# A change to a kernel

A Trainium2 kernel in Tile. Each change is traced through the code before it is run; then its result is given, and at the end why.

## The inputs

From the reference program:

~~~python
D_MODEL = 1024
BATCH = 1
SEQ = 256
DEPTH = 2
HEAD_DIM = 64
HEADS_A = 8
VDIM_A = 2 * HEAD_DIM
WIDTH_A = HEADS_A * VDIM_A
DILATED_GROUPS = ((128, 1), (512, 4), (2048, 16))
N_GROUPS_B = 3
HEADS_PER_GROUP_B = 4
HEADS_B = N_GROUPS_B * HEADS_PER_GROUP_B
WIDTH_B = HEADS_PER_GROUP_B * HEAD_DIM
D_FF = 4 * D_MODEL
ROPE_THETA = 500000.0
ROT_FRACTION = 4
Q_BLOCK = 128
EPS = 1e-6
NEG_INF = -1e30
Q_A_COLS = HEADS_A * 2 * HEAD_DIM
K_A_COLS = HEADS_A * 2 * HEAD_DIM
V_A_COLS = HEADS_A * VDIM_A
QKV_B_COLS = HEADS_B * HEAD_DIM
GATE_COLS = 2 * D_MODEL
IN_COLS = Q_A_COLS + K_A_COLS + V_A_COLS + 3 * QKV_B_COLS + GATE_COLS
IN_SPLITS = (
    Q_A_COLS,
    Q_A_COLS + K_A_COLS,
    Q_A_COLS + K_A_COLS + V_A_COLS,
    Q_A_COLS + K_A_COLS + V_A_COLS + QKV_B_COLS,
    Q_A_COLS + K_A_COLS + V_A_COLS + 2 * QKV_B_COLS,
    Q_A_COLS + K_A_COLS + V_A_COLS + 3 * QKV_B_COLS,
)
DEPTH_2 = 1
CTX_LEN = 256
GRID_W = 64
HY_WIDTH = 512
HY_BANDS = 16
def setup_inputs(seed=0):
    out = dict(first_inputs(seed))
    for name, value in second_inputs(seed + 1).items():
        if name != "x":
            out[name + "_2"] = value
    return out
def setup_inputs(seed=0):
    import zlib
    import numpy as np
    out = dict(_drawn_inputs(seed))
    spreads = {}
    factors = {'norm_mix_g': 6.361,
     'qk_gain_a': 8.0,
     'lambda_a': 5.119,
     'subln_g_a': 4.854,
     'qk_gain_b': 8.0,
     'gate_bias': 8.0,
     'norm2_post_2': 4.232,
     'hy_conv_b_2': 33.172,
     'hy_ffn_b1_2': 24.168,
     'hy_ffn_b2_2': 30.2,
     'hy_freq_2': 64.0,
     'rw_w_up_2': 2.823,
     'rw_ln_g_2': 50.43,
     'rw_ln_b_2': 200.0,
     'norm1_pre_2': 3.863,
     'norm1_post_2': 6.365,
     'hy_ffn_w1_2': 8.0,
     'hy_ffn_w2_2': 8.0,
     'hy_ffn_w3_2': 8.0,
     'rw_a0_2': 4.477,
     'rw_r_k_2': 2.817,
     'rw_k_k_2': 3.422}
    for name, (base, spread) in spreads.items():
        noise = np.random.default_rng([zlib.crc32(name.encode()), seed]).standard_normal(out[name].shape)
        drawn = base * np.exp(spread * noise) if base else spread * noise
        out[name] = jnp.asarray(drawn.astype(out[name].dtype))
    for name, factor in factors.items():
        out[name] = (out[name] * factor).astype(out[name].dtype)
    return out
~~~

## The kernel

This version passes the check below. Parts that the changes do not touch are left out, as marked.

~~~python
import math
from contextlib import ExitStack
import numpy as np
import concourse.bass as bass
import concourse.tile as tile
from concourse import mybir
from concourse.masks import make_identity
FT = mybir.dt.float32
FR = mybir.dt.float32r
I32 = mybir.dt.int32
AF = mybir.ActivationFunctionType
OP = mybir.AluOpType
AX = mybir.AxisListType
PSUM = bass.MemoryType.PSUM
D = 1024
S = 256
HA = 8
DH = 64
KT = D // 128
TWO_PI = 2.0 * math.pi
EPS = 1e-6
NPAIR = 13
PICKS = (0, 1, 4)
SLOTW = 1024
SPARE = 4
# ... lines 26 to 28 left out
    def __init__(self, v, tag):
        self.v, self.tag = v, tag
    def __getitem__(self, i):
        return self.v[i]
class Halves:
    def __init__(self, parts, per):
        self.parts, self.per = parts, per
    def __getitem__(self, i):
        p, k = i[0], i[1]
        if isinstance(k, slice):
            a, b = k.start, k.stop
            assert a // self.per == (b - 1) // self.per
            return self.parts[a // self.per][(p, slice(a % self.per, a % self.per + b - a)) + tuple(i[2:])]
        return self.parts[k // self.per][(p, k % self.per) + tuple(i[2:])]
class Stream:
    def __init__(self, g, chunks, rooms, ahead, whole):
        self.g, self.chunks, self.rooms, self.ahead = g, chunks, rooms, ahead
        self.retired = set()
        self.whole, self.used = whole, None
        self.raw = {}
        self.loaded = 0
        self.asides = [c for c, ch in enumerate(chunks) if not ch[3]]
        self.order = [(c, i) for c, ch in enumerate(chunks) if ch[3] for i in range(len(ch[3]))]
        self.split_pos = 0
        self.take_pos = 0
        self.parts = {}
    def pump_loads(self, most=-1):
        g = self.g
        while most and self.loaded < len(self.chunks) and self.rooms:
            key, ap, shape, _, _ = self.chunks[self.loaded]
            k, n = shape
            room = self.rooms.pop(0)
            t = (g.early if room == "wraw3" else g.wraw).tile([128, 2048], FT, name=room, tag=room)
            v = t[:, :k * n].rearrange("p (k n) -> p k n", k=k)
            g.nc.sync.dma_start(v, ap)
            self.raw[self.loaded] = v, room
            self.loaded += 1
            most -= 1
    def pump_splits(self):
        g = self.g
        nc = g.nc
        while self.split_pos < len(self.order) and self.split_pos < self.take_pos + self.ahead:
# ... lines 71 to 80 left out
            hl = g.wsp.tile([128, 2, 1024], FR, name="whl", tag="whl")
# ... lines 82 to 89 left out
    def free(self, c):
        room = self.raw.pop(c)[1]
        if room not in self.retired:
            self.rooms.append(room)
        self.pump_loads()
    def serve(self, upto):
        while self.asides and self.asides[0] < upto:
            c = self.asides.pop(0)
            self.chunks[c][4](self.raw[c][0])
            self.free(c)
# ... lines 100 to 114 left out
    def __init__(self, I, load):
        self.load = load
        self.aps = []
        for e in range(16):
            for n in ("exp_w1_2", "exp_w3_2"):
                w = I[n][0, e].rearrange("(k p) n -> k p n", p=128)
                self.aps += [w[k] for k in range(8)]
            w = I["exp_w2_2"][0, e].rearrange("(m p j) n -> m p (j n)", p=128, j=2)
            self.aps += [w[m] for m in range(8)]
        self.full, self.pos, self.back = [], 0, 0
    def more(self, rooms):
        for r in rooms:
            self.fill(r)
    def fill(self, room):
        if self.pos < len(self.aps):
            t = room[0]()
            self.load(t, self.aps[self.pos])
            self.full.append((t, room))
            self.pos += 1
        else:
            room[1]()
    def take(self):
        return self.full[0][0]
    def done(self):
        room = self.full.pop(0)[1]
        if self.back:
            self.back -= 1
            room[1]()
        else:
            self.fill(room)
def _linspace(a, b, n):
    f = np.float32
    step = (np.arange(n, dtype=f) / f(n - 1)).astype(f)
    o = (f(a) * (f(1) - step) + f(b) * step).astype(f)
    o[-1] = f(b)
    return o
# ... lines 151 to 185 left out
def vectors():
    v = [("c", "c", None, 8), ("c_2", "c_2", None, 8), ("c_ctx_2", "c_ctx_2", None, 8)]
    for l in range(2):
        v += [(f"ada_b{l}", "ada_b", l, 48), (f"g_mix{l}", "norm_mix_g", l, 8), (f"g_mlp{l}", "norm_mlp_g", l, 8),
              (f"gate_b{l}", "gate_bias", l, 16), (f"subln{l}", "subln_g_a", l, 1), (f"qka{l}", "qk_gain_a", l, 2),
              (f"qkb{l}", "qk_gain_b", l, 2)]
    for n, w in (("mod_b", 48), ("norm1_pre", 8), ("norm1_post", 8), ("norm2_pre", 8), ("norm2_post", 8), ("hy_conv_w", 36),
                 ("hy_conv_b", 12), ("hy_bias", 4), ("rw_mu", 28), ("rw_w0", 8), ("rw_a0", 8), ("rw_k_k", 4), ("rw_k_a", 4),
                 ("rw_r_k", 4), ("rw_ln_g", 4), ("rw_ln_b", 4), ("hy_ffn_b1", 1), ("hy_ffn_b2", 1), ("hy_freq", 1)):
        v.append((n, n + "_2", None, w))
    return v
def lay_out(inputs):
    arrays = dict(inputs)
    cols = []
    for _, n, part, w in vectors():
# ... lines 201 to 203 left out
        if a.shape[-1] == 64 and a.size == 64 * w:
            a = np.tile(a.reshape(w, 64), 2)
# ... lines 206 to 211 left out
def build(tc, I, out):
    nc = tc.nc
    with ExitStack() as es:
        g = Ctx()
        g.nc, g.tc = nc, tc
        g.cp = es.enter_context(tc.tile_pool(name="cp", bufs=1))
        g.wraw = es.enter_context(tc.tile_pool(name="wrawp", bufs=1))
        g.wsp = es.enter_context(tc.tile_pool(name="wspp", bufs=3))
        g.act = es.enter_context(tc.tile_pool(name="act", bufs=1))
        g.wk = es.enter_context(tc.tile_pool(name="wk", bufs=2))
        g.dram = es.enter_context(tc.tile_pool(name="dram", bufs=2, space=bass.MemoryType.DRAM))
        g.ps = es.enter_context(tc.tile_pool(name="ps", bufs=2, space=PSUM))
        early = es.enter_context(ExitStack())
        g.early = early.enter_context(tc.tile_pool(name="early", bufs=1))
        def late():
            early.close()
            return es.enter_context(tc.tile_pool(name="late", bufs=1))
        g.late = late
        _build(g, I, out)
def _build(g, I, out):
    nc, tc, cp, act, wk = g.nc, g.tc, g.cp, g.act, g.wk
    uid = [0]
    def pst(tag, dt=FT):
        uid[0] += 1
        return g.ps.tile([128, 512], dt, name=f"{tag}{uid[0]}", tag=tag, bufs={"mm": 3, "x": 4, "g": 1}[tag])
    def const(name, shape, dt=FT, pool=cp):
        return pool.tile(shape, dt, name=name, tag=name)
    class Pair:
        def __init__(self, tag, pool, width=2):
            self.tag, self.pool, self.width = tag, pool, width
            self.used, self.freed, self.tile, self.dt = set(), [0] * width, None, None
        def new(self, dt=FT):
            uid[0] += 1
            self.tile = self.pool.tile([128, self.width * SLOTW], dt, name=f"{self.tag}_{uid[0]}", tag=self.tag)
            self.dt = dt
            return self.tile
    pairs = [Pair(f"s{i}", act) for i in range(NPAIR)]
    clock = [0]
    def slot(name, shape, dt=FT, newest=False):
        n = int(np.prod(shape[1:]))
        assert n <= SLOTW, (name, shape)
        free = [(q.freed[h] if q.used else max(q.freed), i, h) for i, q in enumerate(pairs) for h in range(q.width)
                if h not in q.used and (not q.used or q.dt == dt)]
        halves = [f for f in free if pairs[f[1]].used]
        _, i, h = (max if newest else min)(halves if halves and sum(not q.used for q in pairs) <= SPARE else free)
        q = pairs[i]
        if not q.used:
            q.new(dt)
        q.used.add(h)
        v = q.tile[:shape[0], SLOTW * h:SLOTW * h + n]
        if len(shape) > 2:
            ax = "abcde"[:len(shape) - 1]
            v = v.rearrange(f"p ({' '.join(ax)}) -> p {' '.join(ax)}", **{a: d for a, d in zip(ax[1:], shape[2:])})
        return Slot(v, (q, h))
    def drop(*ts):
        for t in ts:
            q, h = t.tag
            q.used.remove(h)
            clock[0] += 1
            q.freed[h] = clock[0]
    SLOTS = {"t1": 5, "t2": 8, "small": 16}
    def wt(name, shape, dt=FT):
        uid[0] += 1
        n = int(np.prod(shape[1:]))
        tag = "small" if n <= 32 else "t1" if n <= 256 else "t2"
        assert n <= 516, (name, shape)
        return wk.tile(shape, dt, name=f"{name}_{uid[0]}", tag=tag, bufs=SLOTS[tag])
    def mm(*a, **k):
        nc.tensor.matmul(*a, **k)
    def mm3(o, wh, wl, xh, xl, start, stop, **kw):
        mm(o, wh, xh, start=start, stop=False, **kw)
        mm(o, wh, xl, start=False, stop=False, **kw)
        mm(o, wl, xh, start=False, stop=stop, **kw)
    def tall(w):
        return w.rearrange("(k p) n -> p k n", p=128)
    def by_tile(key, w, c0, c1):
        v = tall(w)
        return [(key, v[:, :, a:min(a + 256, c1)], (KT, min(a + 256, c1) - a),
                 [(0, KT, j, j + 128) for j in range(0, min(a + 256, c1) - a, 128)], None) for a in range(c0, c1, 256)]
    def by_rows(key, w, a, b):
        v = tall(w)
        step = 1024 // (b - a)
        return [(key, v[:, k0:k0 + 2 * step, a:b], (2 * step, b - a), [(k, k + step, 0, b - a) for k in (0, step)], None)
                for k0 in range(0, KT, 2 * step)]
    def by_fours(key, w):
        v = tall(w)
        return [(key, v[:, :, a:a + 512], (4, 512), [(0, 4, 0, 256), (0, 4, 256, 512)], None) for a in (0, 512)]
    mods = [const(f"mod{i}", [128, 48, 1 + i // 2]) for i in range(3)]
    def modulation(m, i):
# ... lines 301 to 303 left out
        def use(k):
            def f(w):
# ... lines 306 to 312 left out
                if k == 1:
                    st["a"] = g.early.tile([128, 512], FT, name=f"gacc{m}{i}", tag="gacc")
# ... lines 315 to 332 left out
    def among(main, asides):
        asides = [ch for a in asides for ch in modulation(*a)]
        out, n = [], 0
        for i, ch in enumerate(main):
            while n * len(main) < (i + 0.5) * len(asides):
                out.append(asides[n])
                n += 1
            out.append(ch)
        return out
# ... lines 342 to 355 left out
    def mlp_chunks(l):
        up = tall(I["w_mlp_up"][l])
        dn = I["w_mlp_down"][l].rearrange("(c k p) n -> c p k n", p=128, k=4)
        o = []
        for c in range(9):
            if c < 8:
                for a in range(512 * c, 512 * c + 512, 256):
                    o.append((("up", l), up[:, :, a:a + 256], (KT, 256), [(0, KT, 0, 128), (0, KT, 128, 256)], None))
            if c:
                for a in (0, 512):
                    o.append((("dn", l), dn[c - 1, :, :, a:a + 512], (4, 512), [(0, 4, 0, 256), (0, 4, 256, 512)], None))
        return o
# ... lines 368 to 383 left out
    ident = const("ident", [128, 128])
# ... lines 385 to 393 left out
    for name, _, _, w in vectors():
# ... lines 395 to 400 left out
        hs = [slot("mod0w", [128, 2, 512]) for _ in range(2)]
# ... lines 402 to 422 left out
    def cond(name, names):
        t = const(name, [128, KT, 32], pool=g.early)
        nc.vector.memset(t, 0.0)
        for i, n in enumerate(names):
            nc.scalar.activation(t[:, :, i:i + 1], col[n][:, :, None], AF.Silu)
        return t
    conds = [cond("cond1", ["c"]), cond("cond2", ["c_2", "c_ctx_2"])]
    def mod0_steps(n):
        for _ in range(n):
            hs = mod0w.pop(0)
            mod0.pop(0)[4]([hs[j // 2][:, j % 2] for j in range(4)])
            drop(*hs)
# ... lines 435 to 450 left out
    def whole_gains(l):
        for ab in "ab":
            for r in (0, 64):
                nc.vector.memset(col[f"qk{ab}{l}"][r:r + 16, :], 1.0)
# ... lines 455 to 466 left out
        nc.scalar.activation(cos_t, angr, AF.Sin, scale=0.5)
# ... lines 468 to 490 left out
        nc.vector.tensor_reduce(lams, lamp, axis=AX.X, op=OP.add)
# ... lines 492 to 502 left out
    def others():
# ... lines 504 to 520 left out
        yield
    def rsq(ss, scale, add):
        sh = list(ss.shape)
        u, y = wt("ru", sh), wt("ry", sh)
        nc.vector.tensor_scalar(u, ss, scale, add, op0=OP.mult, op1=OP.add)
        nc.gpsimd.tensor_tensor(y, u, nhalf[:sh[0]].to_broadcast(sh), op=OP.pow)
        return y
    class Sums:
        def __init__(self):
            self.p, self.n = pst("x"), 0
        def add2(self, x):
            sq = wt("sq", [128, 2, S])
            nc.scalar.activation(sq, x, AF.Square)
            for j in range(2):
                q = 32 * (self.n % 4)
                mm(self.p[q:q + 32, :S], ones[:, 0:32], sq[:, j], start=self.n < 4, stop=self.n >= 4)
                self.n += 1
        def rs(self, scale):
            part = wt("part", [128, S])
            nc.scalar.copy(part, self.p[:, :S])
            p = pst("x")
            for t in range(2):
                mm(p[:, t:t + 1], part[:, 128 * t:128 * t + 128], ones[:, 0:1], start=True, stop=True)
            return rsq(p[:, 0:2], scale / 32, EPS)
    def squares(x):
        ss = Sums()
        for k in range(0, KT, 2):
            ss.add2(x[:, k:k + 2])
        return ss
    def on_all(rs):
        p = pst("x")
        for t in range(2):
            dg = wt("dg", [128, 128])
            nc.vector.tensor_scalar(dg, ident, rs[:, t:t + 1], None, op0=OP.mult)
            mm(p[:, 128 * t:128 * t + 128], ones, dg, start=True, stop=True)
        return p[:, :S]
    def rms_bcast(x):
        return on_all(squares(x).rs(1.0 / D))
    def split(dst_h, dst_l, src):
        nc.scalar.copy(dst_h, src)
        nc.vector.tensor_sub(dst_l, src, dst_h.bitcast(FT))
    def halves(name, dt=FT):
        return Halves([slot(name, [128, 4, S], dt) for _ in range(2)], 4)
    def modulate(x, mul, add, exact=None, rs=None):
# ... lines 565 to 568 left out
        for k2 in range(0, KT, 2):
# ... lines 570 to 572 left out
            for k in range(2):
                m, a = mul[:, k2 + k:k2 + k + 1], add[:, k2 + k:k2 + k + 1]
                nc.scalar.activation(hH[:, k2 + k], xr[:, k], AF.Identity, scale=m, bias=a)
                if k < 0:
                    nc.scalar.activation(xn[:, k], xr[:, k], AF.Identity, scale=m, bias=a)
                else:
                    nc.vector.tensor_scalar(xn[:, k], xr[:, k], m, a, op0=OP.mult, op1=OP.add)
            nc.vector.tensor_sub(hL[:, k2:k2 + 2], xn, hH[:, k2:k2 + 2].bitcast(FT))
        return hH, hL
    def dropall(*hs):
        for h in hs:
            drop(*h.parts)
    def wst(key, xh, xl, nk, tiles, finish, per=1, outer=False, bank="mm"):
        for j0 in range(0, tiles, 2):
            p = pst(bank)
            nj = min(2, tiles - j0)
            if j0 == 0 and outer:
                w = [ws.piece(key) for _ in range(2 // per)]
                for k in range(nk):
                    for j in range(2):
                        cs = slice(128 * (j % per), 128 * (j % per) + 128)
                        wh, wl = (q[:, k, cs] for q in w[j // per])
                        mm3(p[:, 256 * j:256 * j + 256], wh, wl, xh[:, k], xl[:, k],
                            k == 0 and j == 0, k == nk - 1, skip_group_check=True)
                yield
                yield
            for j in range(0 if j0 or not outer else 2, nj):
                if j % per == 0:
                    wh, wl = ws.piece(key)
                for k in range(nk):
                    cs = slice(128 * (j % per), 128 * (j % per) + 128)
                    if wl is None:
                        mm(p[:, 256 * j:256 * j + 256], wh[:, k, cs], xh[:, k], start=k == 0, stop=k == nk - 1)
# ... lines 606 to 610 left out
    def alternate(gens):
        gens = list(gens)
        while gens:
            for g_ in list(gens):
                if next(g_, run) is run:
                    gens.remove(g_)
                else:
                    yield
    def staggered(gens, lag):
        live, i = [], 0
        gens = list(gens)
        while gens or live:
            if gens and i % lag == 0:
                live.insert(0, gens.pop(0))
            i += 1
            for g_ in list(live):
                if next(g_, run) is run:
                    live.remove(g_)
                else:
                    yield
    def urgent(gen, n):
        while True:
            with tc.high_priority(n):
                done = next(gen, run) is run
            if done:
                return
            yield
    def run(*gens):
        for _ in alternate(gens):
            pass
    def layer(l):
# ... lines 642 to 650 left out
        def projs(*todo):
            rest_ = iter(())
            for n, finish in todo:
                ps = [pst("mm") for _ in range(2)]
                for _ in proj(n, ps):
                    next(rest_, None)
                    yield
                for _ in rest_:
                    pass
                rest_ = alternate([finish(ps[t][:, :n], t, n) for t in range(2)])
            for _ in rest_:
                yield
        def proj(n, ps):
            step = 1024 // n
            for k0 in range(0, KT, step):
                wh, wl = ws.piece(("in", l))
                for t in range(2):
                    for k in range(step):
                        kk = k0 + k
                        o = ps[t][:, :n]
                        ts_ = slice(128 * t, 128 * t + 128)
                        mm(o, hH[:, kk, ts_], wh[:, k], start=kk == 0, stop=False)
                        mm(o, hH[:, kk, ts_], wl[:, k], start=False, stop=False)
                        mm(o, hL[:, kk, ts_], wh[:, k], start=False, stop=kk == KT - 1)
                    yield
        def qk_finish(ab, c, dst, pair0):
            gv = col[f"qk{ab}{l}"][:, c:c + 1]
            def f(p, t, n):
                t1, t2 = rope[l, ab, c]
                nh = n // 64
                qn = wt("qn", [128, 512])
                nc.scalar.copy(qn[:, :n], p)
                sq = wt("qsq", [128, 512])
                nc.scalar.activation(sq[:, :n], qn[:, :n], AF.Square)
                ss = wt("qss", [128, 8])
                nc.vector.tensor_reduce(ss[:, :nh], sq[:, :n].rearrange("p (h d) -> p h d", d=64), axis=AX.X, op=OP.add)
                ss = rsq(ss[:, :nh], 1.0 / DH, EPS)
                yield
                qv = qn[:, :n].rearrange("p (h d) -> p h d", d=64)
                nc.vector.tensor_tensor(qv, qv, ss[:, :nh, None].to_broadcast([128, nh, 64]), op=OP.mult)
                ra = wt("ropea", [128, 8, 16])
                rb = wt("ropeb", [128, 8, 16])
                nc.vector.tensor_tensor(ra[:, :nh], qv[:, :, 0:16], t1[:, t, None, :].to_broadcast([128, nh, 16]), op=OP.mult)
                for a, b in ((0, 8), (8, 0)):
                    nc.vector.tensor_tensor(rb[:, :nh, a:a + 8], qv[:, :, b:b + 8],
                                            t2[:, t, None, a:a + 8].to_broadcast([128, nh, 8]), op=OP.mult)
                nc.vector.tensor_add(qv[:, :, 0:16], ra[:, :nh], rb[:, :nh])
                yield
                with tc.high_priority(-30):
                    pt = pst("x")
                    for j in range(n // 128):
                        nc.tensor.transpose(pt[:, 128 * j:128 * j + 128], qn[:, 128 * j:128 * j + 128], ident)
                    nc.scalar.activation(dst[:, pair0:pair0 + n // 128, 128 * t:128 * t + 128],
                                         pt[:, :n].rearrange("p (j q) -> p j q", q=128), AF.Copy, scale=gv)
            return f
        def v_finish(dst):
            def f(p, t, n):
                nc.scalar.copy(dst[:, t, :n], p)
                yield
            return f
        qT = halves("qT")
        kT = halves("kT")
        vA = [slot("vA", [128, 2, 512]) for _ in range(2)]
        oaH = halves("oaH", FR)
        oaL = halves("oaL", FR)
        osc = wt("osc", [128, 1])
        nc.vector.tensor_scalar(osc, col[f"subln{l}"], 1.0 - (0.8 - 0.6 * math.exp(-0.3 * l)), None, op0=OP.mult)
        def attn_a(h, oh, ss, i0):
            pc = [pst("x") for _ in range(2)]
            for c in range(2):
                for t in range(2):
                    mm(pc[c][:, 256 * t:256 * t + 256], qT[64 * c:64 * c + 64, h, 128 * t:128 * t + 128],
                       kT[64 * c:64 * c + 64, h, :], start=True, stop=True)
            P, sm = [], []
            yield
            for c in range(2):
                m = wt("am", [128, 2])
                nc.vector.tensor_reduce(m, pc[c].rearrange("p (t k) -> p t k", t=2), axis=AX.X, op=OP.max)
                nc.vector.tensor_scalar(m, m, -0.125, None, op0=OP.mult)
                e = wt("aP", [128, 2, S])
                s = wt("as", [128, 2])
                for t in range(2):
                    nc.scalar.activation(e[:, t], pc[c][:, 256 * t:256 * t + 256], AF.Exp, bias=m[:, t:t + 1],
                                         scale=0.125, accum_out=s[:, t:t + 1])
                P.append(e)
                sm.append(s)
            r = wt("ar", [128, 2])
            nc.vector.reciprocal(r, sm[1])
            nc.vector.scalar_tensor_tensor(r, r, late["neglam"][:, l:l + 1], sm[0], op0=OP.mult, op1=OP.mult)
            nc.vector.reciprocal(i0, sm[0])
            w = P[1]
            for t in range(2):
                nc.vector.scalar_tensor_tensor(w[:, t], P[1][:, t], r[:, t:t + 1], P[0][:, t], op0=OP.mult, op1=OP.add)
            yield
            pw = pst("x")
            for kt in range(2):
                for t in range(2):
                    nc.tensor.transpose(pw[:, 256 * kt + 128 * t:256 * kt + 128 * t + 128],
                                        w[:, t, 128 * kt:128 * kt + 128], ident)
            wT = wt("awT", [128, 2, S])
            nc.scalar.copy(wT, pw.rearrange("p (k q) -> p k q", k=2))
            yield
            po = pst("x")
            for t in range(2):
                for kt in range(2):
                    mm(po[:, 128 * t:128 * t + 128], wT[:, kt, 128 * t:128 * t + 128],
                       vA[h // 4][:, kt, 128 * (h % 4):128 * (h % 4) + 128], start=kt == 0, stop=kt == 1)
            nc.vector.tensor_copy(oh, po[:, :S].rearrange("p (t v) -> p t v", t=2))
            for t in range(2):
                junk = wt("ao", [128, 128])
                nc.scalar.activation(junk, po[:, 128 * t:128 * t + 128], AF.Square, accum_out=ss[:, t:t + 1])
            yield
        def heads_a(half):
            o = slot("o", [128, 4, 2, 128])
            ss, i0 = wt("oss", [128, 4, 2]), wt("oi", [128, 4, 2])
            yield from staggered((attn_a(4 * half + j, o[:, j], ss[:, j], i0[:, j]) for j in range(4)), 2)
            nc.vector.tensor_mul(ss, ss, i0)
            nc.vector.tensor_mul(ss, ss, i0)
# ... lines 769 to 771 left out
            for j in range(0, 4, 2):
                o2 = o[:, j:j + 2].rearrange("p j t v -> p (j t) v")
                f2 = f[:, j:j + 2].rearrange("p j t -> p (j t)")
                nc.vector.tensor_tensor(o2, o2, f2[:, :, None].to_broadcast([128, 4, 128]), op=OP.mult)
                p = pst("x")
                for i in range(4):
                    nc.tensor.transpose(p[:, 128 * i:128 * i + 128], o2[:, i], ident)
                h = 4 * half + j
                pv = p.rearrange("p (j t) -> p j t", j=2)
                nc.scalar.activation(oaH[:, h:h + 2], pv, AF.Copy, scale=osc)
                nc.vector.scalar_tensor_tensor(oaL[:, h:h + 2], pv, osc, oaH[:, h:h + 2].bitcast(FT), op0=OP.mult,
                                               op1=OP.subtract)
                yield
            drop(o)
        def proj_a(half):
            yield from projs((512, qk_finish("a", 0, qT, 4 * half)), (512, qk_finish("a", 1, kT, 4 * half)),
                             (512, v_finish(vA[half])))
        def proj_b():
            q, k = ([(512, qk_finish("b", c, dst, 0)), (256, qk_finish("b", c, dst, 4))] for c, dst in ((0, qTb), (1, kTb)))
            yield from projs(*q, *k, (512, v_finish(vB[0])), (256, v_finish(vB[1])))
        if l:
            run(proj_a(0))
        else:
            run(proj_a(0), tables())
        run(proj_a(1), urgent(heads_a(0), 0), *(() if l else [others()]))
        tail = slot("bqk", [128, 2, 2, S])
        qTb = Halves([slot("qb", [128, 4, S]), tail[:, 0]], 4)
        kTb = Halves([slot("kb", [128, 4, S]), tail[:, 1]], 4)
        vB = [slot("vB", [128, 2, 512]), slot("vB2", [128, 2, S])]
        run(proj_b(), urgent(heads_a(1), 0))
        dropall(qT, kT)
        drop(*vA)
        ob = slot("ob", [128, 2, 2, S], FR)
        obH, obL = ob[:, 0], ob[:, 1]
        maskt = slot("maskc", [128, 4, S])
        nc.gpsimd.dma_start(maskt.v, I["c_mask"])
        def attn_b(hh):
            r0 = 64 * (hh % 2)
            pT = []
            for t in range(2):
                pa, pb = pst("x"), pst("x")
                sc = slot("bsc", [128, 3, S])
                for gi in range(3):
                    j = (4 * gi + hh) // 2
                    o = pa[:, 256 * gi - 256:256 * gi] if gi else pb[:, :256]
                    mm(o, qTb[r0:r0 + 64, j, 128 * t:128 * t + 128], kTb[r0:r0 + 64, j, :], start=True, stop=True)
                nc.vector.tensor_tensor(sc[:, 1:3], pa.rearrange("p (g k) -> p g k", g=2), maskt[:, 2:4], op=OP.add)
                nc.vector.tensor_tensor(sc[:, 0], pb[:, :256], maskt[:, t], op=OP.add)
                m = wt("bm", [128, 1])
                nc.vector.tensor_reduce(m, sc.v, axis=AX.XY, op=OP.max)
                nc.vector.tensor_scalar(m, m, -0.125, None, op0=OP.mult)
                s = wt("bs", [128, 1])
                nc.scalar.activation(sc.v, sc.v, AF.Exp, bias=m, scale=0.125, accum_out=s)
                nc.vector.reciprocal(s, s)
                nc.vector.tensor_scalar(sc.v, sc.v, s, None, op0=OP.mult)
                pT.append(sc)
                yield
            po = pst("x")
            for gi in range(3):
                pw = pst("x")
                for kt in range(2):
                    for t in range(2):
                        nc.tensor.transpose(pw[:, 256 * kt + 128 * t:256 * kt + 128 * t + 128],
                                            pT[t][:, gi, 128 * kt:128 * kt + 128], ident)
                PT = wt("bPT", [128, 2, S])
                nc.vector.tensor_copy(PT, pw.rearrange("p (k q) -> p k q", k=2))
                for kt in range(2):
                    vh = 4 * (gi % 2) + hh
                    mm(po[r0:r0 + 64, :S], vB[gi // 2][:, kt, 64 * vh:64 * vh + 64], PT[:, kt],
                       start=gi == 0 and kt == 0, stop=gi == 2 and kt == 1)
                yield
            drop(*pT)
            nc.scalar.copy(obH[r0:r0 + 64, hh // 2], po[r0:r0 + 64, :S])
            nc.vector.tensor_sub(obL[r0:r0 + 64, hh // 2], po[r0:r0 + 64, :S], obH[r0:r0 + 64, hh // 2].bitcast(FT))
        def heads_b():
            hs = [attn_b(hh) for hh in range(4)]
            for i in range(5):
                if i < 4:
                    for _ in range(2):
                        next(hs[i])
                        yield
                if i:
                    yield from hs[i - 1]
        gt = [halves("gate"), halves("gate")]
        hgb = wt("hgb", [128, 16])
        nc.vector.tensor_scalar(hgb, col[f"gate_b{l}"], 0.5, None, op0=OP.mult)
        def gate_finish(p, j0, nj):
            dst = gt[j0 // 8]
            for j in range(2):
                nc.scalar.activation(dst[:, (j0 + j) % 8], p[:, j], AF.Tanh, scale=0.5, bias=hgb[:, j0 + j:j0 + j + 1])
        run(wst(("gate", l), hH, hL, KT, 16, gate_finish), urgent(heads_b(), 0))
        drop(qTb.parts[0], kTb.parts[0], tail, *vB, maskt)
        dropall(hH, hL)
        yH, yL = halves("yH", FR), halves("yL", FR)
        ya = halves("ya")
        def a_finish(p, j0, nj):
            nc.vector.scalar_tensor_tensor(ya[:, j0:j0 + 2], gt[0][:, j0:j0 + 2], 1.0, p, op0=OP.add, op1=OP.mult)
        def b_finish(p, j0):
            t = wt("yb", [128, 2, S])
            nc.vector.scalar_tensor_tensor(t, gt[1][:, j0:j0 + 2], 1.0, p, op0=OP.add, op1=OP.mult)
            nc.vector.tensor_add(t, t, ya[:, j0:j0 + 2])
            split(yH[:, j0:j0 + 2], yL[:, j0:j0 + 2], t)
        run(wst(("ba", l), oaH, oaL, KT, 8, a_finish))
        for q in range(2):
            wh, wl = ws.piece(("bb", l))
            for pr in range(2):
                p = pst("mm")
                for j in range(2):
                    cs = slice(256 * pr + 128 * j, 256 * pr + 128 * j + 128)
                    for k in range(2):
                        mm3(p[:, 256 * j:256 * j + 256], wh[:, k, cs], wl[:, k, cs], obH[:, k], obL[:, k], k == 0, k == 1)
                b_finish(p.rearrange("p (j t) -> p j t", j=2), 4 * q + 2 * pr)
        dropall(*gt, ya, oaH, oaL)
        drop(ob)
        def res_finish(gate):
            def f(p, j0, nj):
                for j in range(2):
                    nc.vector.scalar_tensor_tensor(xT[:, j0 + j], p[:, j], gate[:, j0 + j:j0 + j + 1], xT[:, j0 + j],
                                                   op0=OP.mult, op1=OP.add)
            return f
        if l == 0:
            rest.append(second())
        hg = const(f"hg{l}", [128, KT])
        nc.vector.tensor_scalar(hg, mod[:, 16:24, 0], 0.5, None, op0=OP.mult)
# ... lines 896 to 899 left out
        ctx_proj, ctx_states, hyena_filter, _ = rest[0]
# ... lines 901 to 904 left out
        def up(c):
            uh, ul = us[c % 2]
            def f(p, j0, nj):
                r = wt("relu", [128, 2, S])
                nc.scalar.activation(r, p, AF.Relu)
                nc.vector.tensor_mul(r, r, r)
                split(uh[:, j0:j0 + 2], ul[:, j0:j0 + 2], r)
            yield from wst(("up", l), hH, hL, KT, 4, f, outer=c == 0)
        def mlp():
            yield from up(0)
            for c in range(8):
                if c + 1 < 8:
                    yield from up(c + 1)
                yield from wst(("dn", l), *us[c % 2], 4, 8, res_finish(mod[:, 40:48, 0]), per=2)
        if l:
            ws.retired.add("wraw3")
        for _ in mlp():
            next(bg, None)
        run(bg)
        drop(*us[0], *us[1])
        dropall(hH, hL)
    KAPPA = math.exp(-0.5)
    def to_rows(dst, src, n, width=4):
        for n0 in range(0, n, width):
            p = pst("x")
            for j in range(width):
                nc.tensor.transpose(p[:, 128 * j:128 * j + 128], src(n0 + j), ident)
            dst(n0, p[:, :128 * width])
    def second():
        def m2(i, v):
            return mods[2][:, 8 * i:8 * i + 8, v]
# ... lines 936 to 945 left out
        for par in range(2):
            r = slice(64 * par, 64 * par + 64)
            nc.vector.memset(blk[r, r], 1.0)
            nc.vector.tensor_copy(i64[r], ident[r, r])
            for ct in range(4):
                nc.vector.memset(hsel[r, ct, 2 * ct + par:2 * ct + par + 1], 1.0)
# ... lines 952 to 954 left out
        for ct in range(4):
            nc.tensor.transpose(p[:8, 128 * ct:128 * ct + 128], hsel[:, ct], ident)
        nc.vector.tensor_copy(hselT, p[:8].rearrange("p (a b) -> p a b", a=4))
        cmask = kept[:, 1]
# ... lines 959 to 978 left out
        def padded(p, nj):
            t = wt("pad", [128, 2, S + 2])
            nc.gpsimd.memset(t[:, :nj, 0:S + 2:S + 1], 0.0)
            nc.scalar.copy(t[:, :nj, 1:S + 1], p)
            return t
        def stencil(dst, t, j, wm, wp, wn, bias=None):
            nc.scalar.activation(dst, t[:, j, 1:S + 1], AF.Copy if bias is None else AF.Identity, scale=wm,
                                 **({} if bias is None else {"bias": bias}))
            nc.vector.scalar_tensor_tensor(dst, t[:, j, 0:S], wp, dst, op0=OP.mult, op1=OP.add)
            nc.vector.scalar_tensor_tensor(dst, t[:, j, 2:S + 2], wn, dst, op0=OP.mult, op1=OP.add)
        def mix_finish(dst, where):
            def f(p, j0, nj):
                t = padded(p, nj)
                for j in range(nj):
                    i = where[j0 + j]
                    stencil(dst[j0 + j], t, j, mus[:, i:i + 1], mu[:, i:i + 1], mu[:, 14 + i:15 + i])
            return f
        HALF = (slice(0, 64), slice(64, 128))
        def tiled(ap):
            return ap.rearrange("p a (c t) -> p a c t", t=64)
        def bcast_heads(small, use):
            p = pst("x")
            for t in range(2):
                nc.tensor.transpose(p[:8, 128 * t:128 * t + 128], small[:, 8 * t:8 * t + 8], ident)
            y = wt("hb", [8, S])
            nc.vector.tensor_copy(y, p[:8, :S])
            for ct in (0, 2):
                p = pst("x")
                for j in range(2):
                    mm(p[:, 256 * j:256 * j + 256], hselT[:, ct + j], y, start=True, stop=True)
                use(ct, p.rearrange("p (j t) -> p j t", j=2))
        def front(z, emit, R):
# ... lines 1011 to 1013 left out
            for ct in range(4):
# ... lines 1015 to 1017 left out
                for t in range(2):
                    mm(p[:, 8 * t:8 * t + 8], sq[:, 128 * t:128 * t + 128], hsel[:, ct], start=ct == 0 and t == 0,
                       stop=ct == 3, skip_group_check=True)
            ss = wt("kss", [128, 16])
            nc.vector.tensor_scalar(ss, p[:, :16], 1e-24, None, op0=OP.max)
            nc.gpsimd.tensor_tensor(ss, ss, nhalf.to_broadcast([128, 16]), op=OP.pow)
            yield
# ... lines 1025 to 1027 left out
            for t in range(2):
                vs = slot("vs", [128, 2, 2, 4, 64])
                for c in range(2):
                    R.vs.append(vs[:, c])
                    p = pst("x")
                    for ct in range(4):
# ... lines 1034 to 1036 left out
                    for par in range(2):
                        o = HALF[1 - par]
                        nc.scalar.copy(vs[o, c, par], p[o, :256].rearrange("p (a x) -> p a x", a=4))
                R.held.append(vs)
                yield
            if emit:
                R.km = slot("kms", [128, 4, S])
            else:
                drop(v)
            yield from staggered((front_tile(z, emit, R, nkk, d, t) for d in range(2) for t in range(2)), 1)
        def front_tile(z, emit, R, nkk, d, t):
            k, wa = z.k, z.wa
            ts_ = slice(128 * t, 128 * t + 128)
            sg, a = wt("sg", [128, 4, 128]), wt("ia", [128, 4, 128])
            for dst, r, b in ((sg, slice(0, 64), hw0), (a, slice(64, 128), ha0)):
                p = pst("x")
                for ct in range(4):
                    mm(p[:, 128 * ct:128 * ct + 128], wup[r, d, 128 * ct:128 * ct + 128], wa[r, ts_], start=True, stop=True)
                for ct in range(4):
                    nc.scalar.activation(dst[:, ct], p[:, 128 * ct:128 * ct + 128], AF.Tanh, scale=0.5,
                                         bias=b[:, 4 * d + ct:4 * d + ct + 1])
            nc.scalar.activation(sg, sg, AF.Identity, scale=0.5, bias=half)
            cs = wt("cs", [128, 4, 128])
            f1, f2 = sg.rearrange("p a t -> p (a t)"), cs.rearrange("p a t -> p (a t)")
            st = slice(None, None, -1) if d else slice(None)
            nc.vector.tensor_tensor_scan(f2[:, st], cmask, f1[:, st], 0.0, op0=OP.mult, op1=OP.add)
            e2 = sg
            nc.scalar.activation(e2, cs, AF.Exp, scale=-KAPPA)
            nc.scalar.activation(cs, cs, AF.Exp, scale=KAPPA)
            km = R.km[:, :, ts_] if emit and d == 0 else wt("km", [128, 4, 128])
            for ct in range(4):
                nc.scalar.activation(km[:, ct], a[:, ct], AF.Identity, scale=hka[:, ct:ct + 1], bias=hkb[:, ct:ct + 1])
            nc.vector.tensor_tensor(km, km, k[:, :, ts_], op=OP.mult)
            nc.vector.scalar_tensor_tensor(a, a, 1.0, nkk[:, :, ts_], op0=OP.add, op1=OP.mult)
# ... lines 1071 to 1073 left out
            if emit:
                R.ar[d, t] = slot("AR", [128, 2, 4, 128])
                AR = R.ar[d, t].v
            else:
                if t == 0:
                    R.ar[d, 0] = R.ar[d, 1] = slot("AR", [128, 2, 1, 4, 128])
                AR = R.ar[d, 0][:, t]
# ... lines 1081 to 1086 left out
            BK = slot("BK", [128, 4, 2, 2, 64])
# ... lines 1088 to 1104 left out
            T = R.T[d][:, 2 * t:2 * t + 2]
# ... lines 1106 to 1125 left out
        def prepare(emit, R, d, c):
            t, c2 = c // 2, c % 2
            BK, AR = R.bk[d, t], R.a[d, t]
# ... lines 1129 to 1168 left out
        def invert(emit, R):
            P, X = slot("P", [128, 32, 32]), slot("X", [128, 32, 32])
# ... lines 1171 to 1187 left out
            for t in range(2):
                for d in range(2):
                    e1, e2 = 32 * d, 32 * (1 - d)
                    T = R.T[d][:, 2 * t:2 * t + 2]
# ... lines 1192 to 1229 left out
            def bank(p):
                return p[:, :256].rearrange("p (a x) -> p a x", a=4)
# ... lines 1232 to 1271 left out
        def first(emit, R):
            for d in range(2):
                yield from prepare(emit, R, d, 3 * d)
# ... lines 1275 to 1301 left out
        def record():
            R = Ctx()
            R.ar, R.a, R.pr, R.bk, R.bkr, R.T, R.bks, R.held_, R.held, R.gone = {}, {}, {}, {}, {}, {}, {}, {}, [], []
            R.dl = g.dram.tile([128, 1024], FT, name=f"dl{uid[0]}", tag="dl")
            R.dx = g.dram.tile([128, 1024], FT, name=f"dx{uid[0]}", tag="dx")
            return R
# ... lines 1308 to 1312 left out
        C = Ctx()
        def ctx_proj():
            C.k, C.v, C.w = slot("ck", [128, 4, S]), slot("cv", [128, 4, S]), slot("cw", [128, S])
            run(wst("ctx", *chL, KT, 9, mix_finish([q[:, i] for q in (C.k, C.v) for i in range(4)] + [C.w.v], range(4, 13))))
            dropall(*chL)
        def ctx_states():
            R = record()
            C.wa = C.w.v
            yield from front(C, False, R)
            drop(C.w)
            yield from alternate([invert(False, R), first(False, R)])
            yield from back(False, R)
        H_ = Ctx()
        def hyena_filter():
# ... lines 1327 to 1366 left out
            H_.d = g.dram.tile([128, 5, 512], FT, name="hyd", tag="hyd", bufs=1)
# ... lines 1368 to 1371 left out
        def hyena_transforms():
            dft = H_.dft = [slot("dft", [128, 2, 2, S]), slot("dft1", [128, 1024])]
            nc.gpsimd.dma_start(dft[0].v, I["c_dft"][:, 0:2])
            H_.C, H_.S = dft[0][:, 0], dft[0][:, 1]
            H_.ST = dft[1][:, 0:512].rearrange("p (k n) -> p k n", k=2)
            nc.gpsimd.dma_start(H_.ST, I["c_dft"][:, 2])
        def hyena_operands():
            hyena_transforms()
            H_.P, H_.Q, H_.P0 = slot("P", [128, 2, 512]), slot("Q", [128, 2, 512]), H_.dft[1][:, 512:1024]
            nc.sync.dma_start(H_.P.v, H_.d[:, 0:2])
            nc.sync.dma_start(H_.Q.v, H_.d[:, 2:4])
            nc.sync.dma_start(H_.P0, H_.d[:, 4])
# ... lines 1384 to 1421 left out
        def tokens():
# ... lines 1423 to 1433 left out
            def hy_finish(p, j0, nj):
                t = padded(p, nj)
                for j in range(nj):
                    i = j0 + j
                    stencil(u3[i // 4][:, i % 4], t, j, cw[:, 12 + i:13 + i], cw[:, i:i + 1], cw[:, 24 + i:25 + i], cb[:, i:i + 1])
# ... lines 1439 to 1448 left out
            def gate_finish(dst):
                def f(p, j0, nj):
                    nc.scalar.activation(dst[:, j0:j0 + 2], p, AF.Tanh, scale=0.5)
                return f
            def hy_out(p, j0, nj):
                nc.vector.scalar_tensor_tensor(ya[:, j0:j0 + 2], ya[:, j0:j0 + 2], 1.0, p, op0=OP.add, op1=OP.mult)
            def gates():
                yield from wst("gate2", h, None, KT, 8, gate_finish(ya))
                yield from wst("hy_proj", H_.y, None, 4, 8, hy_out, per=2)
                drop(H_.y)
                yield from wst("gate2", h, None, KT, 8, gate_finish(gt), bank="g")
                dropall(h)
                yield
            R = record()
            def bonus():
                bon = R.km
                for ct in range(4):
                    nc.vector.scalar_tensor_tensor(bon[:, ct], bon[:, ct], col["rw_r_k"][:, ct:ct + 1], z.r[:, ct],
                                                   op0=OP.mult, op1=OP.mult)
                for ct in (0, 2):
                    p = pst("x")
                    for j in range(2):
                        mm(p[:, 256 * j:256 * j + 256], blk, bon[:, ct + j], start=True, stop=True)
                    nc.vector.tensor_tensor(bon[:, ct:ct + 2], z.v[:, ct:ct + 2], p.rearrange("p (j t) -> p j t", j=2), op=OP.mult)
                drop(z.r, z.v, wups)
# ... lines 1474 to 1497 left out
            def both(tag, ct, lhs, src):
                p = pst(tag)
                for j in range(2):
                    mm(p[:, 256 * j:256 * j + 256], lhs(ct + j), src(ct + j), start=True, stop=True)
                return p.rearrange("p (j t) -> p j t", j=2)
# ... lines 1503 to 1521 left out
            def norm(ct, p):
                y2 = y[:, ct:ct + 2]
                nc.vector.tensor_tensor(y2, y2, p, op=OP.mult)
                nc.vector.tensor_tensor(y2, y2, bon[:, ct:ct + 2], op=OP.add)
                split(ywH[:, ct:ct + 2], ywL[:, ct:ct + 2], y2)
# ... lines 1527 to 1529 left out
            def rw_out(p, j0, nj):
                t = wt("yb", [128, 2, S])
                nc.vector.scalar_tensor_tensor(t, gt[:, j0:j0 + 2], 1.0, p, op0=OP.add, op1=OP.mult)
                nc.gpsimd.tensor_add(t, t, ya[:, j0:j0 + 2])
                split(yH[:, j0:j0 + 2], yL[:, j0:j0 + 2], t)
# ... lines 1535 to 1540 left out
            def out_finish(p, j0, nj):
                ss.add2(p)
                for j in range(nj):
                    nc.vector.tensor_scalar(mx[:, j0 + j], p[:, j], pre[:, 3, j0 + j:j0 + j + 1], None, op0=OP.mult)
# ... lines 1545 to 1554 left out
    def slot_rooms(whole):
        def room(q):
            q.used = {0, 1}
            def back():
                clock[0] += 1
                q.used, q.freed = set(), [clock[0]] * 2
            return q.new, back
        return [room(q) for q in whole]
    def stream_rooms():
        def room(pool, tag):
            return lambda: pool.tile([128, 2048], FT, name=tag, tag=tag), lambda: None
        return [room(g.wraw, r) for r in ws.rooms] + [room(g.wsp, "whl")] * 3
# ... lines 1567 to 1609 left out
        nc.vector.tensor_reduce(m, aff, axis=AX.X, op=OP.max)
        nc.vector.tensor_tensor(aff, aff, m[:, :, None].to_broadcast([128, 2, 16]), op=OP.subtract)
        nc.scalar.activation(aff, aff, AF.Exp)
        nc.vector.tensor_reduce(m, aff, axis=AX.X, op=OP.add)
# ... lines 1614 to 1626 left out
        for _ in range(4):
# ... lines 1628 to 1660 left out
        def hidden():
            p = pst("mm")
            for k in range(KT):
                w = ex.take()
                for c in range(4):
                    mm(p[32 * c:32 * c + 32, :], x_[:, k, ee], w[:, 512 * c:512 * c + 512], start=k == 0, stop=k == KT - 1)
                ex.done()
            return p
# ... lines 1669 to 1722 left out
            def part(t, i):
                p = pst("x")
                mm(p, gT[64 * i:64 * i + 64, 128 * t:128 * t + 128], ty[64 * i:64 * i + 64], start=True, stop=True)
                return p
# ... lines 1727 to 1756 left out
def kernel(**inputs):
# ... lines 1758 to 1761 left out
    for name, a in list(lay_out(inputs).items()) + list(constants().items()):
        arrays["in_" + name] = a
        aps[name] = nc.dram_tensor("in_" + name, a.shape, mybir.dt.from_np(a.dtype), kind="ExternalInput").ap()
    out = nc.dram_tensor("out_0", (1, S, D), FT, kind="ExternalOutput").ap()
# ... lines 1766 to 1770 left out
~~~

## The check

Each version is built for the chip and then run in the instruction-level simulator with its race detector on. The run must end, and the outputs must be finite and agree with the reference within bounds. A version can fail by a data race, a semaphore race, a deadlock, NaN or inf, wrong values, a read of memory that it has not written, or a refusal by the build. The simulator fills memory that was never written with NaN and refuses most reads of bytes that still belong to an earlier tile. Tile gives a tile its slot at its first write; tiles of one tag take their slots in the order in which the code first writes them, while other ready work may be reordered; a deadlock over slots is found when the kernel is built.

## Change 1, to the kernel above

~~~diff
--- before.py
+++ after.py
@@ -717,8 +717,8 @@
         nc.vector.tensor_scalar(osc, col[f"subln{l}"], 1.0 - (0.8 - 0.6 * math.exp(-0.3 * l)), None, op0=OP.mult)
         def attn_a(h, oh, ss, i0):
             pc = [pst("x") for _ in range(2)]
-            for c in range(2):
-                for t in range(2):
+            for t in range(2):
+                for c in range(2):
                     mm(pc[c][:, 256 * t:256 * t + 256], qT[64 * c:64 * c + 64, h, 128 * t:128 * t + 128],
                        kT[64 * c:64 * c + 64, h, :], start=True, stop=True)
             P, sm = [], []
@@ -805,53 +805,51 @@
         obH, obL = ob[:, 0], ob[:, 1]
         maskt = slot("maskc", [128, 4, S])
         nc.gpsimd.dma_start(maskt.v, I["c_mask"])
-        def attn_b(hh):
-            r0 = 64 * (hh % 2)
-            pT = []
+        def attn_b(j2):
+            pT = [[None, None], [None, None]]
             for t in range(2):
-                pa, pb = pst("x"), pst("x")
-                sc = slot("bsc", [128, 3, S])
-                for gi in range(3):
-                    j = (4 * gi + hh) // 2
-                    o = pa[:, 256 * gi - 256:256 * gi] if gi else pb[:, :256]
-                    mm(o, qTb[r0:r0 + 64, j, 128 * t:128 * t + 128], kTb[r0:r0 + 64, j, :], start=True, stop=True)
-                nc.vector.tensor_tensor(sc[:, 1:3], pa.rearrange("p (g k) -> p g k", g=2), maskt[:, 2:4], op=OP.add)
-                nc.vector.tensor_tensor(sc[:, 0], pb[:, :256], maskt[:, t], op=OP.add)
-                m = wt("bm", [128, 1])
-                nc.vector.tensor_reduce(m, sc.v, axis=AX.XY, op=OP.max)
-                nc.vector.tensor_scalar(m, m, -0.125, None, op0=OP.mult)
-                s = wt("bs", [128, 1])
-                nc.scalar.activation(sc.v, sc.v, AF.Exp, bias=m, scale=0.125, accum_out=s)
-                nc.vector.reciprocal(s, s)
-                nc.vector.tensor_scalar(sc.v, sc.v, s, None, op0=OP.mult)
-                pT.append(sc)
-                yield
+                pg, pb = [pst("x") for _ in range(2)], pst("x")
+                for gi in (1, 2, 0):
+                    for h in range(2):
+                        j, r = 2 * gi + j2, slice(64 * h, 64 * h + 64)
+                        o = pg[h][:, 256 * gi - 256:256 * gi] if gi else pb[:, 256 * h:256 * h + 256]
+                        mm(o, qTb[r, j, 128 * t:128 * t + 128], kTb[r, j, :], start=True, stop=True)
+                for h in range(2):
+                    sc = pT[h][t] = slot("bsc", [128, 3, S])
+                    nc.vector.tensor_tensor(sc[:, 1:3], pg[h].rearrange("p (g k) -> p g k", g=2), maskt[:, 2:4], op=OP.add)
+                    nc.vector.tensor_tensor(sc[:, 0], pb[:, 256 * h:256 * h + 256], maskt[:, t], op=OP.add)
+                    m = wt("bm", [128, 1])
+                    nc.vector.tensor_reduce(m, sc.v, axis=AX.XY, op=OP.max)
+                    nc.vector.tensor_scalar(m, m, -0.125, None, op0=OP.mult)
+                    s = wt("bs", [128, 1])
+                    nc.scalar.activation(sc.v, sc.v, AF.Exp, bias=m, scale=0.125, accum_out=s)
+                    nc.vector.reciprocal(s, s)
+                    nc.vector.tensor_scalar(sc.v, sc.v, s, None, op0=OP.mult)
+                    yield
             po = pst("x")
             for gi in range(3):
-                pw = pst("x")
+                PT = []
+                for h in range(2):
+                    pw = pst("x")
+                    for kt in range(2):
+                        for t in range(2):
+                            nc.tensor.transpose(pw[:, 256 * kt + 128 * t:256 * kt + 128 * t + 128],
+                                                pT[h][t][:, gi, 128 * kt:128 * kt + 128], ident)
+                    PT.append(wt("bPT", [128, 2, S]))
+                    (nc.scalar.copy if h else nc.vector.tensor_copy)(PT[h], pw.rearrange("p (k q) -> p k q", k=2))
+                yield
                 for kt in range(2):
-                    for t in range(2):
-                        nc.tensor.transpose(pw[:, 256 * kt + 128 * t:256 * kt + 128 * t + 128],
-                                            pT[t][:, gi, 128 * kt:128 * kt + 128], ident)
-                PT = wt("bPT", [128, 2, S])
-                nc.vector.tensor_copy(PT, pw.rearrange("p (k q) -> p k q", k=2))
-                for kt in range(2):
-                    vh = 4 * (gi % 2) + hh
-                    mm(po[r0:r0 + 64, :S], vB[gi // 2][:, kt, 64 * vh:64 * vh + 64], PT[:, kt],
-                       start=gi == 0 and kt == 0, stop=gi == 2 and kt == 1)
+                    for h in range(2):
+                        vh = 4 * (gi % 2) + 2 * j2 + h
+                        mm(po[64 * h:64 * h + 64, :S], vB[gi // 2][:, kt, 64 * vh:64 * vh + 64], PT[h][:, kt],
+                           start=gi == 0 and kt == 0, stop=gi == 2 and kt == 1)
                 yield
-            drop(*pT)
-            nc.scalar.copy(obH[r0:r0 + 64, hh // 2], po[r0:r0 + 64, :S])
-            nc.vector.tensor_sub(obL[r0:r0 + 64, hh // 2], po[r0:r0 + 64, :S], obH[r0:r0 + 64, hh // 2].bitcast(FT))
+            drop(*pT[0], *pT[1])
+            nc.scalar.copy(obH[:, j2], po[:, :S])
+            nc.vector.tensor_sub(obL[:, j2], po[:, :S], obH[:, j2].bitcast(FT))
         def heads_b():
-            hs = [attn_b(hh) for hh in range(4)]
-            for i in range(5):
-                if i < 4:
-                    for _ in range(2):
-                        next(hs[i])
-                        yield
-                if i:
-                    yield from hs[i - 1]
+            for j2 in range(2):
+                yield from attn_b(j2)
         gt = [halves("gate"), halves("gate")]
         hgb = wt("hgb", [128, 16])
         nc.vector.tensor_scalar(hgb, col[f"gate_b{l}"], 0.5, None, op0=OP.mult)
~~~

### Trace

1. The diff, hunk by hunk.
- Hunk 1, `attn_a`: the loops over `c` and `t` around the score matmul swap. It touches `pc[0]`, `pc[1]` (tag "x", `bufs` 4) and the `qT`/`kT` rows `64*c`.
- Hunk 2a, `attn_b(j2)`, scores: two heads per call, three "x" tiles `pg[0]`, `pg[1]`, `pb`. `pb` now takes two matmuls, at columns `256*h`.
- Hunk 2b, softmax: four "bsc" slots in `pT[h][t]`, tags "small" (`bm`, `bs`), `maskt`.
- Hunk 2c, transposes and P·V: `pw` per head, two `bPT` tiles (tag "t2"), a new `nc.scalar.copy` from PSUM, and `po` written on both partition halves.
- Hunk 2d: the `obH`/`obL` writes cover 128 partitions. `heads_b` runs `attn_b(0)`, then `attn_b(1)`.

2. Hunk 1. The new order on TensorE:
- (t0,c0): `pc[0][:,0:256]`, operand rows 0:64.
- (t0,c1): `pc[1][:,0:256]`, rows 64:128.
- (t1,c0): `pc[0][:,256:512]`, rows 0:64.
- (t1,c1): `pc[1][:,256:512]`, rows 64:128.

Do two row tiles meet in one bank? `pc[0]` is written only from rows 0:64 and `pc[1]` only from rows 64:128. Both tiles are live until their `tensor_reduce` and `Exp` reads, so they hold different banks. Every matmul has `start=True, stop=True`. The second one into `pc[0]` clears bits, not data, so columns 0:256 stay. First writes still go `pc[0]`, then `pc[1]`. This hunk holds.

3. Indices of hunk 2a. The old head was `hh`, with `j = (4*gi+hh)//2` and `r0 = 64*(hh%2)`. With `hh = 2*j2+h`, `j = 2*gi + j2` and the row is `64*h`, which is what the new line computes. For j2=0 the order gi = 1, 2, 0 gives j = 2, 4, 0. For j2=1 it gives j = 3, 5, 1. `qTb` is `Halves([slot [128,4,S], tail[:,0]], 4)`. j=4 and j=5 map to `tail[:,0]` indices 0 and 1, which has extent 2 and is written by `qk_finish("b", c, dst, 4)` with n=256. All are in range and written beforehand.

4. The score matmuls for j2=0, t=0, in issue order:
- gi=1,h=0: `pg[0][:,0:256]`, rows 0:64.
- gi=1,h=1: `pg[1][:,0:256]`, rows 64:128.
- gi=2,h=0: `pg[0][:,256:512]`, rows 0:64.
- gi=2,h=1: `pg[1][:,256:512]`, rows 64:128.
- gi=0,h=0: `pb[:,0:256]`, rows 0:64.
- gi=0,h=1: `pb[:,256:512]`, rows 64:128.

Each has K=64, M=128 and N=256. `pg[h]` sees a single row tile. `pb` is one `[128, 512]` fp32 tile: 512 × 4 = 2048 bytes, one bank.

5. Can the last two matmuls be in that bank together? The line is `o = ... if gi else pb[:, 256 * h:256 * h + 256]` with `r = slice(64 * h, 64 * h + 64)`. The h=0 matmul uses array rows 0 to 63 and the h=1 matmul uses rows 64 to 127. Both write all 128 partitions, so all four quadrants of one bank.
- The Trainium skill, "TensorE: Matmul & The Clock Gate", states that the row tile position follows the operands' start partition. It also states that matmuls in distinct row groups run concurrently, starting a few nanoseconds apart. They finish in program order, but they overlap.
- The Trainium skill, "PSUM — Partial Sum Buffer", states that different row tiles may not access one bank at the same time and that software must synchronise them. It reports a measured collision error for that case from 4 fp32 columns up. Here there are 256.

6. What lies between the two? They are consecutive trips of `for h in range(2)`, with no `yield` and no reader of `pb` between them. Their columns are disjoint, so no data dependency joins them. Tile gives two TensorE instructions into one tile queue order only, which is not enough across row tiles. `start=True` on each only clears bits. The old code wrote `pb[:, :256]` once per tile, and `pa` from the one row tile `r0`. Nothing in the new lines waits for the first write to complete before the second starts. The pair recurs at (j2,t) = (0,0), (0,1), (1,0), (1,1) in both layers. This is a PSUM bank conflict, first reached in layer 0 inside `run(wst(("gate", l), ...), urgent(heads_b(), 0))`.

7. PSUM slots, tag "x", 4 slots. The companion generator `wst(("gate", l), ...)` uses `bank="mm"`.
- t=0 holds 3 tiles.
- At t=1, `pg[0]` takes the fourth slot. `pg[1]` and `pb` take slots once the vector adds of t=0 have read theirs. Those adds depend on t=0's matmuls, `maskt` and their `sc` slot.
- `po = pst("x")` gets its slot at its first write, after `pw` of h=0 and h=1. At most `po` plus two `pw` are live.

Each awaited release comes from an instruction written earlier, so no cycle forms.

8. SBUF slots. `attn_b` holds four "bsc" slots, each 3 × 256 = 768 ≤ `SLOTW` 1024, until `drop(*pT[0], *pT[1])`. The old `heads_b` ran both score steps of head i before finishing head i−1, so its peak was also 2 + 2 = 4. `gt` is taken before the generator starts in both versions. `bPT` has n=512, tag "t2", 8 slots, with two live per gi across one `yield`. `gate_finish` takes none. The parts of `wst` at lines 606 to 610 are left out. Space does not grow.

9. The `po` accumulation. The order for gi=0 is (kt0,h0, start), (kt0,h1, start), (kt1,h0), (kt1,h1). Does the second `start` clear the first group's bits? h=0 writes partitions 0:64 (quadrants 0 and 1) and h=1 writes 64:128 (quadrants 2 and 3). The PSUM page gives the cleared region as the bank times the quadrants written, so the groups are independent. Both use K=128, so they are column tiles of the same rows, on disjoint partitions. Whether a group check objects to the interleaving is not shown by the printed lines. `Sums.add2` opens four groups by quadrant in one bank without `skip_group_check`. `vh = 4*(gi%2) + 2*j2 + h` equals the old value. Its largest is 7 for `vB[0]` (columns 448:512) and 3 for `vB[1]` (columns 192:256). Both `stop`s fall at gi=2, kt=1.

10. The new `nc.scalar.copy(PT[1], pw...)` reads PSUM and writes fp32 to SBUF, which ScalarE may do. Its `pw` is a separate tile from the one VectorE copies, so the banks differ. All four transposes fill columns 0:512 before the read. The final `nc.scalar.copy(obH[:, j2], po[:, :S])` and `tensor_sub` read `po` on 128 partitions, all written by the two groups. The subtraction reads `obH` after the copy and has one PSUM input. j2 = 0, 1 covers both `k` that `mm3` later reads.

11. Weighing. Indices, values, slots and space match the old computation (steps 3, 7 to 10), and hunk 1 keeps each row tile in its own bank. The one fault established from the printed lines is the unordered pair of row-tile writes into `pb` (steps 4 to 6). It is present on every schedule, because no wait separates them. A refusal of the interleaved `po` groups has no support in the code. The forecast is a PSUM bank conflict at the first gi=0 pair of `attn_b(0)` in layer 0.

Verdict before the run: it fails with a data race (chance of passing: 10 in 100).

### Result

The version failed with a data race.

~~~text
PsumBankConflict: PSUM bank conflict (core 0): PE WRITE(x352_2053) and the earlier PE WRITE(x352_2053) both use PSUM bank 2, partitions 0-31, and nothing orders them: the earlier instruction is PE instruction #900 and engine PE is only synchronized with PE instructions through #863. PSUM collision: two Tensor Engine matmuls from different row tiles (stationary operands at SBUF partitions 0 and 64, tiling mode 64x128) write the same PSUM bank quadrant (partitions 0-127 and 0-127) without ordering. The PE array runs different row tiles of one tiling mode concurrently; on trn2 this is NRT error 1004 (PSUM_COLLISION) at 4 or more fp32 columns per matmul and silently wrong sums at 1-2 columns.
Prior Instruction I-2058 :  PE Matmult out=[dt.float32@x352_2053_set:[[512, 128], [1, 256]]] in=[dt.float32@s5_201_1208_set:[[2048, 64], [1, 256]], dt.float32@s4_200_1207_set+1024:[[2048, 64], [1, 128]]] start_tensor_calc=True stop_tensor_calc=True tile_size=(64, 128) tile_position=(0, 0) 
Current Instruction I-2059 :  PE Matmult out=[dt.float32@x352_2053_set+256:[[512, 128], [1, 256]]] in=[dt.float32@s5_201_1208_set+131072:[[2048, 64], [1, 256]], dt.float32@s4_200_1207_set+132096:[[2048, 64], [1, 128]]] start_tensor_calc=True stop_tensor_calc=True tile_size=(64, 128) tile_position=(64, 0)  update:S[PE_49]+=4
~~~

## Trying a fix

Steps 4 to 6 found it: x352_2053 is `pb`, whose prior write I-2058 is h=0 at tile_position (0, 0) and current write I-2059 is h=1 at (64, 0), +256 columns. The two row tiles need separate banks; one `pb` per head keeps the paired order.

~~~diff
--- before.py
+++ after.py
@@ -809,14 +809,14 @@
             pT = [[None, None], [None, None]]
             for t in range(2):
-                pg, pb = [pst("x") for _ in range(2)], pst("x")
+                pg, pb = ([pst("x") for _ in range(2)] for _ in range(2))
                 for gi in (1, 2, 0):
                     for h in range(2):
                         j, r = 2 * gi + j2, slice(64 * h, 64 * h + 64)
-                        o = pg[h][:, 256 * gi - 256:256 * gi] if gi else pb[:, 256 * h:256 * h + 256]
+                        o = pg[h][:, 256 * gi - 256:256 * gi] if gi else pb[h][:, :256]
                         mm(o, qTb[r, j, 128 * t:128 * t + 128], kTb[r, j, :], start=True, stop=True)
                 for h in range(2):
                     sc = pT[h][t] = slot("bsc", [128, 3, S])
                     nc.vector.tensor_tensor(sc[:, 1:3], pg[h].rearrange("p (g k) -> p g k", g=2), maskt[:, 2:4], op=OP.add)
-                    nc.vector.tensor_tensor(sc[:, 0], pb[:, 256 * h:256 * h + 256], maskt[:, t], op=OP.add)
+                    nc.vector.tensor_tensor(sc[:, 0], pb[h][:, :256], maskt[:, t], op=OP.add)
                     m = wt("bm", [128, 1])
                     nc.vector.tensor_reduce(m, sc.v, axis=AX.XY, op=OP.max)
~~~

Each score bank now sees one row tile. The "x" tiles per `t` rise from three to four, exactly its `bufs`. The next `t` waits only for vector adds written earlier, so no slot cycle should form. SBUF use is unchanged. The remaining risk is the interleaved `po` groups, not yet reached by the run, but they write separate quadrants as `Sums.add2` does. Passing is likely. Chance of passing: 88 in 100.

The patched version passed the check.

The run confirms that one `pb` tile per head passes the check, with four "x" tiles per `t`; the patched version was not run on a chip. The patch cures the fault without ordering one head's matmuls after the other's; at most, a matmul waits for its slot. It gives up the fourth "x" slot, which the next `t`'s `pg[0]` could have taken before the current adds ended. The printed lines show no other place to mend. No run tested hunk 1 alone.

## Why change 1 failed

The rule comes from the Trainium skill, "PSUM — Partial Sum Buffer": matmuls from different row tiles of one tiling mode may not write the same bank and quadrant without ordering. Before the change, `pb[:, :256]` was written once per tile and `pa` only from rows `r0`, so each bank saw one row tile. A chip would be harmed too: at 256 columns the skill page and the message give error 1004 (not run on a chip).

The trace in hindsight. Steps 4 to 6 decided it. The message's offsets fit j = 0, t = 0, so `attn_b(0)`; layer 0 is likely.

The passing run of the patched version settles two doubts: the check accepted the interleaved `po` groups of step 9, whose lines the patch leaves unchanged, and the build found no slot deadlock with four "x" tiles per `t`, one more than step 7 counted. Step 8 rested partly on the left-out lines of `wst`, and step 9 on unprinted behaviour of the group check. The trace established no second fault, and the run showed none.

To carry over. When a change merges two heads whose operands start at partitions 0 and 64 into one loop of K=64 matmuls, check for every PSUM tile which row tiles write it. Disjoint columns of one bank do not separate two row tiles that write the same quadrants. Separate banks do, and so does a wait for the first matmul to complete.
